# A change to a kernel

A Trainium2 kernel in Tile for eight cores. Each change is traced through the code before it is run; then its result is given, and at the end why.

## The inputs

From the reference program:

~~~python
D_MODEL = 2048
BATCH = 1
SEQ = 512
DEPTH = 1
CHUNK = 64
D_MIX = D_MODEL
SB_HEADS = 8
SB_HEAD_DIM = 128
SB_WIDTH = SB_HEADS * SB_HEAD_DIM
SB_BLOCK = 128
SG_GROUPS = 8
SG_WIDTH = D_MIX - SB_WIDTH
SG_GROUP_DIM = SG_WIDTH // SG_GROUPS
SG_BLOCK = 128
IN_WIDTH = 3 * SB_WIDTH + 2 * SG_WIDTH
PEER_HEADS = 8
PEER_N_KEYS = 128
PEER_N_EXPERTS = PEER_N_KEYS * PEER_N_KEYS
PEER_KEY_DIM = 128
PEER_TOPK = 16
PEER_TOKEN_BLOCK = 128
RMS_EPS = 1e-6
kernel_name = 'hybrid_stickbreak_gmlp_peer'
_drawn_inputs = setup_float32
def setup_float32(seed: int = 0) -> dict:
    key = jax.random.key(0)
    ks = jax.random.split(key, 16)
    f32 = jnp.float32
    nrm = lambda k, shape, scale: jax.random.normal(k, shape, f32) * scale
    gain = lambda k, shape: 1.0 + 0.02 * jax.random.normal(k, shape, f32)
    return {
        'x': jax.random.normal(ks[0], (BATCH, SEQ, D_MODEL), f32),
        'norm_mix': gain(ks[1], (DEPTH, D_MODEL)),
        'w_in': nrm(ks[2], (DEPTH, D_MODEL, IN_WIDTH), D_MODEL ** -0.5),
        'q_norm': gain(ks[3], (DEPTH, SB_HEAD_DIM)),
        'k_norm': gain(ks[4], (DEPTH, SB_HEAD_DIM)),
        'sg_norm': gain(ks[5], (DEPTH, SG_GROUPS, SG_GROUP_DIM)),
        'sg_w': nrm(ks[6], (DEPTH, SG_GROUPS, SG_BLOCK, SG_BLOCK), SG_BLOCK ** -0.5),
        'sg_b': 1.0 + 0.1 * jax.random.normal(ks[7], (DEPTH, SG_GROUPS, SG_BLOCK), f32),
        'out_norm_sb': gain(ks[8], (DEPTH, SB_WIDTH)),
        'out_norm_sg': gain(ks[9], (DEPTH, SG_WIDTH)),
        'w_out': nrm(ks[10], (DEPTH, D_MIX, D_MODEL), D_MIX ** -0.5),
        'norm_ffn': gain(ks[11], (DEPTH, D_MODEL)),
        'peer_w_query': nrm(ks[12], (DEPTH, D_MODEL, PEER_HEADS * 2 * PEER_KEY_DIM), D_MODEL ** -0.5),
        'peer_sub_keys': nrm(ks[13], (DEPTH, 2, PEER_N_KEYS, PEER_KEY_DIM), PEER_KEY_DIM ** -0.5),
        'peer_u': nrm(ks[14], (DEPTH, PEER_N_EXPERTS, D_MODEL), D_MODEL ** -0.5),
        'peer_v': nrm(ks[15], (DEPTH, PEER_N_EXPERTS, D_MODEL), PEER_HEADS ** -0.5),
    }
def setup_float32(seed=0):
    import zlib
    import numpy as np
    out = dict(_drawn_inputs(seed))
    spreads = {}
    factors = {'q_norm': 5.451,
     'k_norm': 5.368,
     'sg_norm': 4.2,
     'out_norm_sb': 3.449,
     'out_norm_sg': 3.451,
     'norm_ffn': 3.034}
    for name, (base, spread) in spreads.items():
        noise = np.random.default_rng([zlib.crc32(name.encode()), seed]).standard_normal(out[name].shape)
        drawn = base * np.exp(spread * noise) if base else spread * noise
        out[name] = __import__('jax').numpy.asarray(drawn.astype(out[name].dtype))
    for name, factor in factors.items():
        out[name] = (out[name] * factor).astype(out[name].dtype)
    return out
def setup_inputs():
    return {k: jnp.asarray(v).astype(jnp.bfloat16) for k, v in setup_float32(0).items()}
~~~

## The kernel

This version passes the check below. Parts that the changes do not touch are left out, as marked.

~~~python
from contextlib import ExitStack
import concourse.bass as bass
from concourse import mybir
from concourse.masks import make_identity
BF = mybir.dt.bfloat16
F32 = mybir.dt.float32
U32 = mybir.dt.uint32
AF = mybir.ActivationFunctionType
ALU = mybir.AluOpType
AX = mybir.AxisListType
GROUPS = [list(range(8))]
EPS = 1e-6
NEG = -3.0e38
KB = 1024
# ... lines 15 to 29 left out
def kernel(tc, ins, outs):
    nc = tc.nc
    out = outs[0]
    with ExitStack() as es:
        const = es.enter_context(tc.sbuf_pool(name="const", bufs=1))
        uvp = es.enter_context(tc.sbuf_pool(name="uvp", bufs=20))
        ph = es.enter_context(tc.sbuf_pool(name="ph", bufs=1))
        small = es.enter_context(tc.sbuf_pool(name="small", bufs=1))
        psb = es.enter_context(tc.psum_pool(name="psb", bufs=5))
        pst = es.enter_context(tc.psum_pool(name="pst", bufs=1))
        psu = es.enter_context(tc.psum_pool(name="psu", bufs=2))
        es.enter_context(tc.manual_schedule(engines={ET.PE, ET.DVE, ET.Activation}))
        def big(name):
            return psb.tile([128, 512], F32, name=name, tag="big")
        def tpb(name):
            return pst.tile([128, 1024], BF, name=name, tag="tp")
        def tpf(name):
            return pst.tile([128, 512], F32, name=name, tag="tp")
# ... lines 48 to 52 left out
        xt = [ph.tile([128, 4, 512], BF, name=f"x{c}", offset=c * 4 * KB) for c in range(4)]
        prow = const.tile([16, 128], BF, name="prow")
        prowq = const.tile([2, 128], BF, name="prowq")
        prows = const.tile([3, 128], BF, name="prows")
        nc.scalar.dma_start(out=prow[:], in_=ins["norm_mix"].rearrange("o (k p) -> (o k) p", p=128))
        win = []
        wn = ins["w_in"]
        for c in range(4):
            w_c = ph.tile([128, 4, 640], BF, name=f"win{c}", offset=40 * KB + c * 5 * KB)
            win.append(w_c)
        def load_w(c, s):
            src = wn[0, c * 512:(c + 1) * 512, bass.ds(pid * 128 + s * 1024, 128)]
            nc.sync.dma_start(out=win[c][:, :, s * 128:(s + 1) * 128], in_=src.rearrange("(k p) c -> p k c", p=128))
        for c in range(4):
            nc.sync.dma_start(out=xt[c][:], in_=ins["x"][0, :, c * 512:(c + 1) * 512].rearrange("(t p) c -> p t c", p=128))
# ... lines 68 to 71 left out
        for s_ in (4, 3, 2):
            for c in range(4):
                load_w(c, s_)
# ... lines 75 to 77 left out
        nfrow = const.tile([1, 256], BF, name="nfrow")
        nc.sync.dma_start(out=nfrow[:], in_=ins["norm_ffn"][:, :])
        sgb = const.tile([1, 128], BF, name="sgb")
        nc.sync.dma_start(out=sgb[:], in_=ins["sg_b"][0, :, :])
        sgw = const.tile([128, 128], BF, name="sgw")
        nc.sync.dma_start(out=sgw[:], in_=ins["sg_w"][0, 0, :, :])
        skey = const.tile([128, 2, 128], BF, name="skey")
        nc.sync.dma_start(out=skey[:], in_=ins["peer_sub_keys"][0].rearrange("s n k -> n s k"))
        x_own = const.tile([128, 4, 256], BF, name="x_own")
        nc.sync.dma_start(out=x_own[:], in_=ins["x"][0, :, bass.ds(pid * 256, 256)].rearrange("(t p) c -> p t c", p=128))
        def load_u(g, eng=None):
            us = uvp.tile([128, 2048], BF, name="us", tag="uv")
# ... lines 90 to 95 stand in the diff
        nc.sync.dma_start(out=omask[:], in_=zsel[:, bass.ds(pid, 8)])
        ident = const.tile([128, 128], BF, name="ident")
        make_identity(nc, ident[:])
        identf = const.tile([128, 128], F32, name="identf")
        make_identity(nc, identf[:])
        ones = const.tile([128, 128], BF, name="ones")
        nc.gpsimd.memset(ones[:], 1.0)
        onesf = const.tile([128, 128], F32, name="onesf")
        nc.gpsimd.memset(onesf[:], 1.0)
        negones = const.tile([128, 128], BF, name="negones")
        nc.gpsimd.memset(negones[:], -1.0)
# ... lines 107 to 115 stand in the diff
        nc.gpsimd.affine_select(out=maskneg[:], in_=zeros[:], pattern=[[1, 128]], compare_op=ALU.is_gt,
                                fill=-30000.0, base=0, channel_multiplier=-1)
        eps = const.tile([128, 1], F32, name="eps")
        nc.gpsimd.memset(eps[:], EPS)
        iota = const.tile([128, 128, 16], BF, name="iota")
        nc.gpsimd.iota(iota[:], pattern=[[1, 128], [0, 16]], base=0, channel_multiplier=0,
                       allow_small_or_imprecise_dtypes=True)
        iota16 = const.tile([128, 16, 64], BF, name="iota16")
        nc.gpsimd.iota(iota16[:], pattern=[[1, 16], [0, 64]], base=0, channel_multiplier=0,
                       allow_small_or_imprecise_dtypes=True)
        nc.scalar.preload_act_table_set("natural_log_exp_and_others")
        def rstd_act(dst, src, scale):
            nc.scalar.activation(dst, src, AF.Ln, scale=scale, bias=eps[:, 0:1])
            nc.scalar.activation(dst, dst, AF.Exp, scale=-0.5)
        def hilo(pay, src, o=512, n=4):
            nc.vector.tensor_copy(pay[:, o:o + n], src)
            nc.vector.tensor_tensor(out=pay[:, o + n:o + 2 * n], in0=src, in1=pay[:, o:o + n], op=ALU.subtract)
# ... lines 133 to 138 stand in the diff
        nc.vector.tensor_copy(gmix[:], gp[:, 0:16])
        ssx = sm([128, 16], "ssx")
        rsx = sm([128, 4], "rsx")
        junk = ph.tile([128, 512], BF, name="junk", offset=20 * KB)
        junk2 = ph.tile([128, 512], BF, name="junk2", offset=22 * KB)
# ... lines 144 to 154 stand in the diff
                for k in range(2):
                    kt = c * 4 + e * 2 + k
                    if e == 0:
                        nc.vector.tensor_scalar(out=hT[:, kt, :], in0=tp[:, k * 512:(k + 1) * 512],
                                                scalar1=gmix[:, kt:kt + 1], scalar2=None, op0=ALU.mult)
# ... lines 160 to 177 stand in the diff
            p = tpf(name + "P")
            for t in range(n):
                dg = pool(f"{name}dg{t}")
                nc.vector.tensor_scalar(out=dg[:], in0=identf[:], scalar1=col[:, t:t + 1], scalar2=None, op0=ALU.mult)
                nc.tensor.matmul(p[:, t * 128:(t + 1) * 128], onesf[:], dg[:], start=True, stop=True)
            nc.vector.tensor_copy(dst, p[:, 0:n * 128])
# ... lines 184 to 186 left out
        ust = [load_u(0), load_u(1)]
        for h in (1, 0):
            w = uvp.tile([128, 8, 256], BF, name="wo", tag="uv")
            nc.sync.dma_start(out=w[:], in_=ins["w_out"][0, h * 1024:(h + 1) * 1024, :].rearrange("(k p) c -> p k c", p=128))
            wo.insert(0, w)
        for h in range(2):
# ... lines 193 to 199 stand in the diff
            for _ in range(n):
                i = fills[0]
                if i >= 32:
                    break
                fills[0] += 1
                g, hf = i // 2, i % 2
                if hf == 0:
                    ut.append(uvp.tile([128, 16, 128], BF, name="ut", tag="uv"))
                if extra and i % 3 == 2:
                    tp = psb.tile([128, 1024], BF, name=f"ut{g}{hf}", tag="big")
                else:
                    tp = utp(f"ut{g}{hf}")
                for k in range(8):
                    kt = hf * 8 + k
                    nc.tensor.transpose(tp[:, k * 128:(k + 1) * 128], ust[g][:, kt * 128:(kt + 1) * 128], ident[:])
                got.append((tp, ut[g][:, hf * 8:(hf + 1) * 8, :].rearrange("p k e -> p (k e)"), hf))
            return got
        def fill_cp(got, engs):
            for (tp, dst, hf), e in zip(got, engs):
                if e == "A":
# ... lines 220 to 227 stand in the diff
        def wcol(kt, s, n=1):
            return win[kt // 4][:, kt % 4, s * 128:(s + n) * 128]
        with tc.sbuf_pool(name="att", bufs=1) as att:
            def projT(s_, name):
                p = big(name)
                for kt in range(16):
                    nc.tensor.matmul(p[:], wcol(kt, s_), hT[:, kt, :], start=kt == 0, stop=kt == 15)
                return p
            def projt(s_, name, ts=(0, 1, 2, 3), p=None):
                p = p or big(name)
                for t in ts:
                    for kt in range(16):
# ... lines 240 to 251 stand in the diff
            ksq = att.tile([128, 512], BF, name="ksq")
            nc.vector.tensor_tensor(out=qx[:], in0=qP[:], in1=rbx[:], op=ALU.mult)
            nc.scalar.activation(qsq[:], qx[:], AF.Square)
            nc.vector.tensor_tensor(out=kx[:], in0=kP[:], in1=rbx[:], op=ALU.mult)
            nc.scalar.activation(ksq[:], kx[:], AF.Square)
            gqk = const.tile([128, 2], F32, name="gqk")
            nc.vector.tensor_copy(gqk[:], gpq[:, 0:2])
            nc.vector.tensor_scalar(out=gqk[:, 0:1], in0=gqk[:, 0:1], scalar1=128.0 ** -0.5, scalar2=None, op0=ALU.mult)
            qms = tpf("qms")
            nc.tensor.matmul(qms[:], ones[:], qsq[:], start=True, stop=True)
            projt(4, "gP", (2,), gP)
            kms = psu.tile([128, 512], F32, name="kms", tag="utp")
            nc.tensor.matmul(kms[:], ones[:], ksq[:], start=True, stop=True)
            projt(4, "gP", (3,), gP)
            def qk2(qx_, ms, gain, name):
                rs = att.tile([128, 512], F32, name="qkrs", bufs=2)
                rstd_act(rs[:], ms[:], 1.0 / 128)
                dst = att.tile([128, 512], F32, name=name + "n")
                nc.vector.scalar_tensor_tensor(out=dst[:], in0=qx_[:], scalar=gain, in1=rs[:],
                                               op0=ALU.mult, op1=ALU.mult)
                return dst
            qn = qk2(qx, qms, gqk[:, 0:1], "q")
            kn = qk2(kx, kms, gqk[:, 1:2], "k")
            fl = fill_mm(1)
            z0 = big("z0")
# ... lines 277 to 286 stand in the diff
            nc.tensor.transpose(gp2[:, 0:3], prows[0:3, :], ident[0:3, 0:3])
            nc.tensor.transpose(gp2[:, 128:256], sgw[:], ident[:])
            nc.tensor.transpose(gp2[:, 256:384], skey[:, 0, :], ident[:])
            nc.tensor.transpose(gp2[:, 384:512], skey[:, 1, :], ident[:])
            bBp = psu.tile([128, 512], F32, name="bBp", tag="utp")
            nc.tensor.matmul(bBp[:, 0:128], ones[0:1, :], sgb[0:1, :], start=True, stop=True)
            nc.tensor.matmul(bBp[:, 128:384], ones[0:1, :], nfrow[0:1, :], start=True, stop=True)
            vP = projt(2, "vP")
            sph = [None] * 3
# ... lines 296 to 313 stand in the diff
                nc.vector.tensor_tensor(out=spl[i][:], in0=f[:], in1=sph[i][:], op=ALU.subtract)
            for i in range(3):
                nabs(i)
            vg = att.tile([128, 512], F32, name="vg")
            for t in range(4):
                nc.scalar.activation(vg[:, t * 128:(t + 1) * 128], gP[:, t * 128:(t + 1) * 128], AF.Gelu,
# ... lines 320 to 322 left out
            us_ = ph.tile([128, 512], F32, name="us_", offset=20 * KB)
            nc.vector.tensor_tensor(out=us_[:], in0=uP[:], in1=rbx[:], op=ALU.mult)
# ... lines 325 to 328 left out
            vsq = ph.tile([128, 512], F32, name="vsq", offset=22 * KB)
            nc.vector.tensor_tensor(out=vsq[:], in0=vg[:], in1=vg[:], op=ALU.mult)
            nc.vector.tensor_reduce(out=ssv[:], in_=vsq[:].rearrange("p (t c) -> p t c", t=4), axis=AX.X, op=ALU.add)
            gains = const.tile([128, 3], F32, name="gains")
            nc.vector.tensor_copy(gains[:], gp2[:, 0:3])
            sgwT = const.tile([128, 128], BF, name="sgwT")
            nc.vector.tensor_copy(sgwT[:], gp2[:, 128:256])
            nc.vector.memset(sgwT[64:128, 0:64], 0.0)
            rsv = sm([128, 4], "rsv")
            rstd_act(rsv[:], ssv[:], 1.0 / 128)
            skT = const.tile([128, 2, 128], BF, name="skT")
            nc.scalar.copy(skT[:].rearrange("p s n -> p (s n)"), gp2[:, 256:512])
            bB = const.tile([128, 384], F32, name="bB")
            nc.scalar.copy(bB[:], bBp[:, 0:384])
            softp(2)
            vb = att.tile([128, 4, 128], BF, name="vb")
            nc.vector.tensor_tensor(out=vb[:], in0=vg[:].rearrange("p (t c) -> p t c", t=4),
                                    in1=rsv[:].unsqueeze(2).to_broadcast([128, 4, 128]), op=ALU.mult)
            hv = [[sph[1][:, 0:512], spl[1][:, 0:512]], [sph[0][:, 0:384], spl[0][:, 0:384]],
                  [sph[2][:, 0:256], spl[2][:, 0:256]], [sph[0][:, 384:512], spl[0][:, 384:512]]]
            wj = [None] * 4
# ... lines 350 to 356 stand in the diff
                                         skip_group_check=True)
                for p in range(2):
# ... lines 359 to 373 stand in the diff
                                           in0=mP[:].rearrange("p (t c) -> p t c", t=4), scalar=gains[:, 0:1],
                                           in1=bB[:, 0:128].unsqueeze(1).to_broadcast([128, 4, 128]),
                                           op0=ALU.mult, op1=ALU.add)
            nc.vector.tensor_tensor(out=ysg[:], in0=ysg[:], in1=uT[:], op=ALU.mult)
# ... lines 378 to 384 stand in the diff
                sp = tpf(name + "ss")
                for t in range(4):
                    nc.tensor.matmul(sp[:, t:t + 1], sq[:, t * 128:(t + 1) * 128], ones[:, 0:1], start=True, stop=True)
# ... lines 388 to 397 stand in the diff
            ysg_all = ph.tile([128, 8, 520], BF, name="sgall", offset=60 * KB)
            ysb_all = ph.tile([128, 8, 520], BF, name="sball", offset=69 * KB)
            with tc.collective(replica_groups=GROUPS, shared_outs=[ysg_all[:], ysb_all[:]], sems=2) as cc:
                i0 = cc.remote_dma_broadcast_einops(ysg_all[:], pay_sg[:], remote_sem=cc.sems[0], repeat="R p f -> S p R f")
                i1 = cc.remote_dma_broadcast_einops(ysb_all[:], pay_sb[:], remote_sem=cc.sems[1], repeat="R p f -> S p R f")
# ... lines 403 to 409 stand in the diff
                rstd_act(rs[:], rs[:], 1.0 / 1024)
                return rs
            rs_sg = ystat(ysg_all, "rssg")
            xP = []
            x1t = ph.tile([128, 4, 256], F32, name="x1t", offset=24 * KB)
            for t in range(4):
                p = big(f"xP{t}")
                xP.append(p)
# ... lines 418 to 420 left out
                nc.vector.scalar_tensor_tensor(out=x1t[:, t, :], in0=p[:, 0:256], scalar=rs_sg[:, t:t + 1],
                                               in1=x_own[:, t, :], op0=ALU.mult, op1=ALU.add)
            rs_sb = ystat(ysb_all, "rssb")
            x1 = const.tile([128, 4, 256], BF, name="x1")
# ... lines 425 to 431 left out
            def x1_el(t):
                x1f = ph.tile([128, 256], F32, name=f"x1f{t}", offset=28 * KB + t * KB)
                nc.vector.scalar_tensor_tensor(out=x1f[:], in0=xP[t][:, 256:512], scalar=rs_sb[:, t:t + 1],
                                               in1=x1t[:, t, :], op0=ALU.mult, op1=ALU.add)
                xg = ph.tile([128, 256], BF, name=f"xg{t}", offset=32 * KB + t * 512)
                nc.vector.tensor_tensor(out=xg[:], in0=x1f[:], in1=bB[:, 128:384], op=ALU.mult)
                xgs[t] = xg
                jk = ph.tile([128, 256], BF, name=f"jk{t}", offset=34 * KB + t * 512)
                nc.scalar.activation(jk[:], x1f[:], AF.Square, accum_out=ss2[:, t:t + 1])
# ... lines 441 to 443 left out
            def x1_tr(t):
                hf, i = t // 2, t % 2
                for j in range(2):
                    nc.tensor.transpose(h2p[hf][:, j * 256 + i * 128:j * 256 + (i + 1) * 128],
                                        xgs[t][:, j * 128:(j + 1) * 128], ident[:])
            def x1_pay(hf):
                pay = ph.tile([128, 516], BF, name=f"h2pay{hf}", offset=36 * KB + hf * 2 * KB)
                hilo(pay, ss2[:, 2 * hf:2 * hf + 2], 512, 2)
                nc.vector.tensor_copy(pay[:, 0:512], h2p[hf][:, 0:512])
                h2pay.append(pay)
# ... lines 454 to 467 left out
            h2 = [ph.tile([128, 8, 516], BF, name=f"h2{hf}", offset=hf * 8256) for hf in range(2)]
            with tc.collective(replica_groups=GROUPS, shared_outs=[h[:] for h in h2], sems=2) as cc:
                inc = [cc.remote_dma_broadcast_einops(h2[hf][:], h2pay[hf][:], remote_sem=cc.sems[hf],
                                                      repeat="R p f -> S p R f") for hf in range(2)]
                for hf in range(2):
                    cc.wait_inc(cc.sems[hf], inc[hf], acquire=[h2[hf][:]])
            fill("VAVAV", True)
        kts = [(r, j) for r in range(8) for j in range(2)]
        h2s = ph.tile([128, 16, 512], BF, name="h2s", offset=60 * KB)
        with tc.sbuf_pool(name="gb", bufs=1) as gb:
            qa = [big("qa0"), big("qa1")]
            rs2 = sm([128, 4], "rs2")
            def h2stat(hf):
                hs = slice(2 * hf, 2 * hf + 2)
                sumhilo(rs2[:, hs], h2[hf], 512, 2)
                rstd_act(rs2[:, hs], rs2[:, hs], 1.0 / 2048)
                rb = gb.tile([128, 256], BF, name=f"rb{hf}")
                return hs, rb
            def qmm(hf, m):
# ... lines 487 to 494 stand in the diff
            qhi = [ph.tile([128, 512], BF, name=f"qhi{m}", offset=56 * KB + m * KB) for m in range(2)]
            qlo = [ph.tile([128, 512], BF, name=f"qlo{m}", offset=58 * KB + m * KB) for m in range(2)]
            qsq = [ph.tile([128, 512], BF, name=f"qsq{m}", offset=21 * KB + m * KB) for m in range(2)]
# ... lines 498 to 512 stand in the diff
            act = ph.tile([128, 16, 512], BF, name="act", offset=24 * KB)
            def ustage(g, hooks=()):
                ap_ = big(f"a{g}")
                for i in range(16):
                    for at, fn in hooks:
                        if at == i:
                            fn()
                    nc.tensor.matmul(ap_[:], ut[g][:, i, :], h2s[:, i, :], start=i == 0, stop=i == 15)
                nc.scalar.activation(act[:, g, :], ap_[:], AF.Gelu)
# ... lines 522 to 534 stand in the diff
                    nc.tensor.matmul(ssqP[:, t:t + 1], qsq[m][:, t * 128:(t + 1) * 128], ones[:, 0:1],
                                     start=m == 0, stop=m == 1)
            ssq = sm([128, 4], "ssq")
            nc.scalar.copy(ssq[:], ssqP[:, 0:4])
            sc = sm([128, 4], "sc")
# ... lines 540 to 546 stand in the diff
            for m in range(2):
                for t in range(4):
                    s_in = sP[m][:, t * 128:(t + 1) * 128]
                    wk = gb.tile([128, 128], F32, name="wk", bufs=2)
# ... lines 551 to 555 left out
            tib = gb.tile([128, 2, 64], BF, name="tib")
            nc.vector.tensor_copy(tib[:], ti[:].rearrange("p m t k -> p m (t k)"))
            cand = ph.tile([128, 4, 16, 16], F32, name="cand", offset=16896)
            nc.vector.tensor_tensor(out=cand[:], in0=tv[:, 0, :, :].unsqueeze(3).to_broadcast([128, 4, 16, 16]),
                                    in1=tv[:, 1, :, :].unsqueeze(2).to_broadcast([128, 4, 16, 16]), op=ALU.add)
            cv = gb.tile([128, 4, 16], F32, name="cv")
            ci = gb.tile([128, 4, 16], U32, name="ci")
            for t in range(4):
                c_in = cand[:, t, :, :].rearrange("p a b -> p (a b)")
                wk2 = gb.tile([128, 256], F32, name="wk2", bufs=2)
# ... lines 566 to 569 left out
                nc.vector.max_index(out=ci[:, t, 8:16], in_max=cv[:, t, 8:16], in_values=wk2[:])
            trip = gb.tile([128, 3, 64], BF, name="trip")
            gd = gb.tile([128, 4, 16], F32, name="gd")
            nc.vector.tensor_tensor(out=sc[:], in0=sc[:], in1=rs2[:], op=ALU.mult)
# ... lines 574 to 580 stand in the diff
            nc.vector.tensor_tensor(out=trip[:, 2, :].rearrange("p (t k) -> p t k", t=4), in0=gd[:],
                                    in1=gz[:].unsqueeze(2).to_broadcast([128, 4, 16]), op=ALU.mult)
            ab2 = gb.tile([128, 2, 64], U32, name="ab2")
# ... lines 584 to 586 left out
            abb = gb.tile([128, 2, 64], BF, name="abb")
            nc.vector.tensor_copy(abb[:], ab2[:])
            for m in range(2):
                eq = gb.tile([128, 16, 64], BF, name="eq")
# ... lines 591 to 593 left out
                pr_ = ph.tile([128, 4, 16, 16], BF, name=f"pr{m}", offset=56 * KB + m * 2 * KB)
                nc.vector.tensor_tensor(out=pr_[:], in0=eqv,
                                        in1=tib[:, m, :].rearrange("p (t a) -> p t a", t=4).unsqueeze(2).to_broadcast([128, 4, 16, 16]),
                                        op=ALU.mult)
# ... lines 598 to 605 stand in the diff
                for q in range(q0, q0 + qn_):
                    for t in range(4):
                        o = (q - q0) * 512 + t * 128
                        nc.tensor.transpose(tr[0:16, o:o + 128], trip[:, q, t * 16:(t + 1) * 16], ident[:])
# ... lines 610 to 617 stand in the diff
                                                     src[:].rearrange("p s q t -> p s (q t)"),
                                                     remote_sem=cc.sems[0], rearrange="R k S t -> S (R k) t")
                cc.wait_inc(cc.sems[0], inc, acquire=[rec[:]])
            gs = ph.tile([128, 128, 64], BF, name="gs", offset=40 * KB)
            for c in range(4):
                oh2 = gb.tile([128, 128, 16], BF, name="oh2", bufs=2)
                oh1 = gb.tile([128, 128, 16], BF, name="oh1", bufs=2)
# ... lines 625 to 629 left out
                nc.vector.tensor_tensor(out=oh1[:], in0=oh1[:],
                                        in1=rec[:, 2, tsl].unsqueeze(1).to_broadcast([128, 128, 16]), op=ALU.mult)
                def gchunk(b, c=c, oh1=oh1, oh2=oh2):
                    gp4 = psu.tile([128, 512], F32, name=f"gp{c}{b}", tag="utp")
                    for i in range(4):
                        t = b * 4 + i
                        nc.tensor.matmul(gp4[:, i * 128:(i + 1) * 128], oh2[:, :, t], oh1[:, :, t], start=True, stop=True)
                    t0 = c * 16 + b * 4
# ... lines 638 to 644 stand in the diff
                    grec[:].rearrange("p r g t -> p r (g t)"),
# ... lines 646 to 652 stand in the diff
                v_g = uvp.tile([128, 2048], BF, name="vt", tag="uv")
                nc.sync.dma_start(out=v_g[:], in_=ins["peer_v"][0, g * 128:(g + 1) * 128, :])
                vt.append(v_g)
            for g in range(16):
                nc.vector.tensor_tensor(out=act[:, g, :].rearrange("p (r t) -> p r t", r=8),
# ... lines 658 to 676 stand in the diff
                part = ph.tile([128, 8, w], BF, name=f"part{t}{c0}", offset=base)
                subs = []
                a = c0
                while a < c1:
                    n = min(512, c1 - a)
                    o = (a - c0) // 8
                    subs.append((a, n, o))
                    op = big(f"o{t}{a}")
                    for g in range(16):
                        nc.tensor.matmul(op[:, 0:n], act[:, g, t * 128:(t + 1) * 128], vt[g][:, a:a + n],
                                         start=g == 0, stop=g == 15)
                    f = n // 8
                    for i in range(n // 256):
                        b = a // 256 + i
                        ns = 256 // f
                        nc.vector.scalar_tensor_tensor(
                            out=part[:, ns * i:ns * (i + 1), o:o + f],
                            in0=x1[:, t, :].rearrange("p (s f) -> p s f", f=f),
                            scalar=omask[:, 7 - b:8 - b],
                            in1=op[:, i * 256:(i + 1) * 256].rearrange("p (s f) -> p s f", f=f),
                            op0=ALU.mult, op1=ALU.add)
                    if a in after:
# ... lines 699 to 713 stand in the diff
~~~

## The check

Each version is built for the chip and then run in the instruction-level simulator with its race detector on. The run must end, and the outputs must be finite and agree with the reference within bounds. A version can fail by a data race, a semaphore race, a deadlock, NaN or inf, wrong values, a read of memory that it has not written, or a refusal by the build. The simulator fills memory that was never written with NaN and refuses most reads of bytes that still belong to an earlier tile. Tile gives a tile its slot at its first write; tiles of one tag take their slots in the order in which the code first writes them, while other ready work may be reordered; a deadlock over slots is found when the kernel is built.

## Change 1, to the kernel above

~~~diff
--- before.py
+++ after.py
@@ -90,6 +90,8 @@
             (eng or nc.sync).dma_start(out=us[:], in_=ins["peer_u"][0, g * 128:(g + 1) * 128, :])
             return us
         zsel = const.tile([128, 15], F32, name="zsel")
+        warm = const.tile([128, 512], BF, name="warm")
+        nc.vector.memset(warm[:], 0.0)
         nc.vector.memset(zsel[:], 0.0)
         nc.vector.memset(zsel[:, 7:8], 1.0)
         omask = const.tile([128, 8], F32, name="omask")
@@ -107,9 +109,6 @@
         negtri = const.tile([128, 128], BF, name="negtri")
         nc.gpsimd.affine_select(out=negtri[:], in_=negones[:], pattern=[[-1, 128]], compare_op=ALU.is_ge,
                                 fill=0.0, base=0, channel_multiplier=1)
-        strict = const.tile([128, 128], F32, name="strict")
-        nc.gpsimd.affine_select(out=strict[:], in_=onesf[:], pattern=[[1, 128]], compare_op=ALU.is_gt,
-                                fill=0.0, base=0, channel_multiplier=-1)
         zeros = const.tile([128, 128], BF, name="zeros")
         nc.gpsimd.memset(zeros[:], 0.0)
         maskneg = const.tile([128, 128], BF, name="maskneg")
@@ -133,6 +132,9 @@
         def sumhilo(dst, allv, o=512, n=4):
             v = allv[:, :, o:o + 2 * n].rearrange("p r (h t) -> p t h r", h=2)
             nc.vector.tensor_reduce(out=dst, in_=v, axis=AX.XY, op=ALU.add)
+        wP = tpf("wP")
+        for _ in range(7):
+            nc.tensor.matmul(wP[:], warm[:, 0:128], warm[:], start=True, stop=True)
         gp = tpb("gp")
         nc.tensor.transpose(gp[:, 0:16], prow[0:16, :], ident[0:16, 0:16])
         gmix = const.tile([128, 16], F32, name="gmix")
@@ -144,11 +146,17 @@
         hT = ph.tile([128, 16, 512], BF, name="hT", offset=24 * KB)
         qP = big("qP")
         kP = big("kP")
-        for c in range(4):
+        def xtr(c):
+            for t in range(4):
+                acc = ssx[:, c * 4 + t:c * 4 + t + 1]
+                if t % 2 == 0:
+                    nc.vector.scalar_tensor_tensor(out=junk2[:], in0=xt[c][:, t, :], scalar=1.0, in1=xt[c][:, t, :],
+                                                   op0=ALU.mult, op1=ALU.mult, accum_out=acc)
+                else:
+                    nc.scalar.activation(junk[:], xt[c][:, t, :], AF.Square, accum_out=acc)
             for e in range(2):
                 tp = utp(f"xT{c}{e}")
                 for k in range(2):
-                    kt = c * 4 + e * 2 + k
                     for t in range(4):
                         nc.tensor.transpose(tp[:, k * 512 + t * 128:k * 512 + t * 128 + 128],
                                             xt[c][:, t, (e * 2 + k) * 128:(e * 2 + k + 1) * 128], ident[:])
@@ -160,18 +168,16 @@
                     else:
                         nc.scalar.activation(hT[:, kt, :], tp[:, k * 512:(k + 1) * 512], AF.Copy,
                                              scale=gmix[:, kt:kt + 1])
-            for t in range(4):
-                acc = ssx[:, c * 4 + t:c * 4 + t + 1]
-                if t % 2 == 0:
-                    nc.vector.scalar_tensor_tensor(out=junk2[:], in0=xt[c][:, t, :], scalar=1.0, in1=xt[c][:, t, :],
-                                                   op0=ALU.mult, op1=ALU.mult, accum_out=acc)
-                else:
-                    nc.scalar.activation(junk[:], xt[c][:, t, :], AF.Square, accum_out=acc)
-            for s_, p in ((0, qP), (1, kP)):
-                for k in range(4):
-                    kt = c * 4 + k
-                    nc.tensor.matmul(p[:], win[c][:, k, s_ * 128:(s_ + 1) * 128], hT[:, kt, :],
-                                     start=kt == 0, stop=kt == 15)
+        def xmm(c, s_, p):
+            for k in range(4):
+                kt = c * 4 + k
+                nc.tensor.matmul(p[:], win[c][:, k, s_ * 128:(s_ + 1) * 128], hT[:, kt, :], start=kt == 0, stop=kt == 15)
+        xtr(0)
+        for c in range(4):
+            xmm(c, 0, qP)
+            if c < 3:
+                xtr(c + 1)
+            xmm(c, 1, kP)
         nc.vector.tensor_reduce(out=rsx[:], in_=ssx[:].rearrange("p (c t) -> p t c", c=4), axis=AX.X, op=ALU.add)
         rstd_act(rsx[:], rsx[:], 1.0 / 2048)
         def bcast_rows(dst, col, n, pool, name):
@@ -193,7 +199,7 @@
             w = uvp.tile([128, 8, 256], BF, name="wq", tag="uv")
             nc.sync.dma_start(out=w[:], in_=ins["peer_w_query"][0, h * 1024:(h + 1) * 1024, :].rearrange("(k p) c -> p k c", p=128))
             wq.append(w)
-        ust += [load_u(g) for g in range(2, 9)]
+        ust += [load_u(g) for g in range(2, 7)]
         fills = [0]
         def fill_mm(n, extra=False):
             got = []
@@ -220,8 +226,6 @@
                     nc.scalar.copy(dst, tp[:])
                 else:
                     nc.vector.tensor_copy(dst, tp[:])
-                if hf == 1 and len(ust) < 16:
-                    ust.append(load_u(len(ust), nc.scalar))
         def fill(engs, extra=False):
             for e in engs:
                 fill_cp(fill_mm(1, extra), e)
@@ -240,12 +244,11 @@
                         nc.tensor.matmul(p[:, t * 128:(t + 1) * 128], hT[:, kt, t * 128:(t + 1) * 128], wcol(kt, s_),
                                          start=kt == 0, stop=kt == 15)
                 return p
-            gP = projt(4, "gP", (0,))
             rbx = ph.tile([128, 512], F32, name="rbx", offset=17 * KB)
             bcast_rows(rbx[:], rsx, 4, lambda nm: att.tile([128, 128], F32, name=nm, tag="dgx", bufs=4), "rbx")
             gpq = utp("gpq")
             nc.tensor.transpose(gpq[:, 0:2], prowq[0:2, :], ident[0:2, 0:2])
-            projt(4, "gP", (1,), gP)
+            gP = projt(4, "gP", (0, 1))
             qx = ph.tile([128, 512], F32, name="qx", offset=12 * KB)
             kx = ph.tile([128, 512], F32, name="kx", offset=14 * KB)
             qsq = att.tile([128, 512], BF, name="qsq")
@@ -277,10 +280,11 @@
             z13 = big("z13")
             z2 = psu.tile([128, 512], F32, name="z2", tag="utp")
             zv = [z0[:, 0:512], z13[:, 0:384], z2[:, 0:256], z13[:, 384:512]]
-            grp = [(z13, 512, ((0, 128), (384, 512))), (z0, 512, ((0, 128),)), (z2, 256, ((0, 128),))]
+            grp = [(z13, 512), (z0, 512), (z2, 256)]
             for j in (3, 1, 0, 2):
                 nc.tensor.matmul(zv[j], kn[:, j * 128:(j + 1) * 128], qn[:, j * 128:512], start=j != 1, stop=True,
                                  skip_group_check=j == 1)
+                nc.tensor.matmul(zv[j][:, 0:128], ident[:], maskneg[:], start=False, stop=True, skip_group_check=True)
             fill_cp(fl, "V")
             uP = projT(3, "uP")
             gp2 = tpb("gp2")
@@ -296,18 +300,16 @@
             spl = [None] * 3
             ab = [None] * 3
             def nabs(i):
-                z_, n, _ = grp[i]
+                z_, n = grp[i]
                 ab[i] = ph.tile([128, n], F32, name=f"ab{i}", offset=i * 2 * KB)
                 nc.scalar.activation(ab[i][:], z_[:, 0:n], AF.Abs)
                 nc.scalar.activation(ab[i][:], ab[i][:], AF.Exp, scale=-1.0)
                 nc.scalar.activation(ab[i][:], ab[i][:], AF.Ln, bias=1.0)
             def softp(i):
-                z_, n, diag = grp[i]
+                z_, n = grp[i]
                 f = ph.tile([128, n], F32, name=f"sp{i}", offset=6 * KB + i * 2 * KB)
                 nc.vector.scalar_tensor_tensor(out=f[:], in0=z_[:, 0:n], scalar=0.0, in1=ab[i][:],
                                                op0=ALU.max, op1=ALU.add)
-                for a, b in diag:
-                    nc.vector.tensor_tensor(out=f[:, a:b], in0=f[:, a:b], in1=strict[:], op=ALU.mult)
                 sph[i] = att.tile([128, n], BF, name=f"sph{i}")
                 spl[i] = att.tile([128, n], BF, name=f"spl{i}")
                 nc.vector.tensor_copy(sph[i][:], f[:])
@@ -350,7 +352,6 @@
             def mass(j):
                 n = 512 - 128 * j
                 z_ = zv[j]
-                nc.tensor.matmul(z_[:, 0:128], ident[:], maskneg[:], start=False, stop=False, skip_group_check=True)
                 for jj in range(3, j, -1):
                     for p in range(2):
                         nc.tensor.matmul(z_[:, 128 * (jj - j):n], negones[:], hv[jj][p], start=False, stop=False,
@@ -359,15 +360,15 @@
                     nc.tensor.matmul(z_[:, 0:n], negtri[:], hv[j][p], start=False, stop=p == 1, skip_group_check=True)
                 wj[j] = att.tile([128, n], BF, name=f"w{j}")
                 nc.scalar.activation(wj[j][:], z_[:, 0:n], AF.Exp)
-            mP = big("mP")
-            for t in range(4):
-                nc.tensor.matmul(mP[:, t * 128:(t + 1) * 128], vb[:, t, :], sgwT[:], start=True, stop=True)
-            mass(3)
-            mass(2)
             vv = att.tile([128, 512], BF, name="vv")
             for t in range(4):
                 nc.scalar.activation(vv[:, t * 128:(t + 1) * 128], vP[:, t * 128:(t + 1) * 128], AF.Copy,
                                      scale=rsx[:, t:t + 1])
+            mass(3)
+            mass(2)
+            mP = big("mP")
+            for t in range(4):
+                nc.tensor.matmul(mP[:, t * 128:(t + 1) * 128], vb[:, t, :], sgwT[:], start=True, stop=True)
             mass(1)
             ysg = att.tile([128, 512], F32, name="ysg")
             nc.vector.scalar_tensor_tensor(out=ysg[:].rearrange("p (t c) -> p t c", t=4),
@@ -378,7 +379,10 @@
             def pay_y(src, gain, name):
                 pay = att.tile([128, 520], BF, name=name + "pay")
                 sq = att.tile([128, 512], BF, name=name + "ysq")
-                nc.scalar.activation(sq[:], src, AF.Square)
+                if name == "sg":
+                    nc.gpsimd.tensor_tensor(out=sq[:], in0=src, in1=src, op=ALU.mult)
+                else:
+                    nc.scalar.activation(sq[:], src, AF.Square)
                 nc.vector.tensor_scalar(out=pay[:, 0:512], in0=src, scalar1=gain, scalar2=None, op0=ALU.mult)
                 return pay, sq
             def pay_ss(pay, sq, name):
@@ -388,10 +392,10 @@
                 hilo(pay, sp[:, 0:4])
             pay_sg, sq_sg = pay_y(ysg[:], gains[:, 2:3], "sg")
             mass(0)
-            pay_ss(pay_sg, sq_sg, "sg")
             yP = big("yP")
             for j in range(4):
                 nc.tensor.matmul(yP[:, j * 128:512], vv[:, j * 128:(j + 1) * 128], wj[j][:], start=j == 0, stop=j == 3)
+            pay_ss(pay_sg, sq_sg, "sg")
             pay_sb, sq_sb = pay_y(yP[:], gains[:, 1:2], "sb")
             fl = fill_mm(2)
             pay_ss(pay_sb, sq_sb, "sb")
@@ -403,7 +407,7 @@
                 cc.wait_inc(cc.sems[0], i0, acquire=[ysg_all[:]])
                 cc.wait_inc(cc.sems[1], i1, acquire=[ysb_all[:]])
             fill_cp(fl, "VA")
-            fill("VVAVA", True)
+            fill("VVAV", True)
             def ystat(allv, name):
                 rs = sm([128, 4], name)
                 sumhilo(rs[:], allv)
@@ -487,8 +491,8 @@
                 for i, (r, j) in enumerate(kts):
                     nc.tensor.matmul(qa[m][:, hf * 256:(hf + 1) * 256], wq[(2 * r + j) // 8][:, (2 * r + j) % 8, m * 128:(m + 1) * 128],
                                      h2[hf][:, r, j * 256:(j + 1) * 256], start=i == 0, stop=i == 15)
-            def h2scale(hf, rb):
-                for r in range(8):
+            def h2scale(hf, rb, r0, r1):
+                for r in range(r0, r1):
                     nc.vector.tensor_tensor(out=h2s[:, 2 * r:2 * r + 2, hf * 256:(hf + 1) * 256],
                                             in0=h2[hf][:, r, 0:512].rearrange("p (j t) -> p j t", j=2),
                                             in1=rb[:].unsqueeze(1).to_broadcast([128, 2, 256]), op=ALU.mult)
@@ -498,15 +502,23 @@
             def qsplit(m):
                 nc.scalar.copy(qhi[m][:], qa[m][:])
                 nc.vector.tensor_tensor(out=qlo[m][:], in0=qa[m][:], in1=qhi[m][:], op=ALU.subtract)
-            for hf in range(2):
-                qmm(hf, 0)
-                hs, rb = h2stat(hf)
-                bcast_rows(rb[:], rs2[:, hs], 2,
-                           lambda nm: gb.tile([128, 128], F32, name=nm, tag="dg2", bufs=2), f"rb{hf}")
-                if hf == 1:
-                    qsplit(0)
-                qmm(hf, 1)
-                h2scale(hf, rb)
+            def rbcast(hf, hs, rb):
+                return bcast_rows(rb[:], rs2[:, hs], 2,
+                                  lambda nm: gb.tile([128, 128], F32, name=nm, tag="dg2", bufs=4), f"rb{hf}")
+            qmm(0, 0)
+            hs0, rb0 = h2stat(0)
+            rbcast(0, hs0, rb0)
+            for g in range(7, 16):
+                ust.append(load_u(g, nc.scalar))
+            qmm(0, 1)
+            h2scale(0, rb0, 0, 4)
+            hs1, rb1 = h2stat(1)
+            rbcast(1, hs1, rb1)
+            h2scale(0, rb0, 4, 8)
+            qmm(1, 0)
+            h2scale(1, rb1, 0, 8)
+            qsplit(0)
+            qmm(1, 1)
             qsplit(1)
             for m in range(2):
                 nc.scalar.activation(qsq[m][:], qa[m][:], AF.Square)
@@ -522,13 +534,14 @@
             def fa():
                 fill("A")
             sP = [big("s1P"), big("s2P")]
-            for m in range(2):
+            def score(m):
                 for t in range(4):
                     for i, q_ in enumerate((qhi[m], qlo[m])):
                         nc.tensor.matmul(sP[m][:, t * 128:(t + 1) * 128], q_[:, t * 128:(t + 1) * 128], skT[:, m, :],
                                          start=i == 0, stop=i == 1)
-                if m == 0:
-                    fill("V")
+            score(0)
+            fill("A")
+            score(1)
             ssqP = tpf("ssqP")
             for t in range(4):
                 for m in range(2):
@@ -540,7 +553,7 @@
             nc.vector.tensor_tensor(out=sc[:], in0=rs2[:], in1=rs2[:], op=ALU.mult)
             nc.vector.tensor_tensor(out=sc[:], in0=sc[:], in1=ssq[:, 0:4], op=ALU.mult)
             rstd_act(sc[:], sc[:], 1.0 / 256)
-            for g in range(4):
+            for g in range(3):
                 ustage(g, ((0, fa), (5, fa), (10, fa)))
             tv = gb.tile([128, 2, 4, 16], F32, name="tv")
             ti = gb.tile([128, 2, 4, 16], U32, name="ti")
@@ -574,7 +587,8 @@
             nc.vector.tensor_tensor(out=gd[:], in0=cv[:], in1=cv[:, :, 0:1].to_broadcast([128, 4, 16]), op=ALU.subtract)
             nc.vector.tensor_tensor(out=gd[:], in0=gd[:], in1=sc[:].unsqueeze(2).to_broadcast([128, 4, 16]), op=ALU.mult)
             nc.scalar.activation(gd[:], gd[:], AF.Exp)
-            ustage(4, ((0, fa), (5, fa), (10, fa)))
+            for g in range(3, 5):
+                ustage(g, ((0, fa), (5, fa), (10, fa)))
             gz = sm([128, 4], "gz")
             nc.vector.tensor_reduce(out=gz[:], in_=gd[:], axis=AX.X, op=ALU.add)
             nc.vector.reciprocal(gz[:], gz[:])
@@ -598,8 +612,6 @@
                 with nc.allow_low_precision("integers below 128 are exact in bf16"):
                     nc.vector.tensor_reduce(out=trip[:, m, :].rearrange("p (t k) -> p t k", t=4), in_=pr_[:],
                                             axis=AX.X, op=ALU.add)
-            ustage(5, ((0, fa), (5, fa), (10, fa)))
-            ustage(6)
             src = gb.tile([16, 8, 3, 64], BF, name="src")
             for q0, qn_ in ((0, 2), (2, 1)):
                 tr = tpb(f"tr{q0}")
@@ -610,8 +622,7 @@
                 for q in range(q0, q0 + qn_):
                     nc.vector.tensor_copy(src[:, :, q, :],
                                           tr[0:16, (q - q0) * 512:(q - q0 + 1) * 512].rearrange("p (s t) -> p s t", s=8))
-            ustage(7)
-            ustage(8)
+            ustage(5, ((0, fa), (5, fa), (10, fa)))
             rec = gb.tile([128, 3, 64], BF, name="rec")
             with tc.collective(replica_groups=GROUPS, shared_outs=[rec[:]], sems=1) as cc:
                 inc = cc.remote_dma_broadcast_einops(rec[:].rearrange("p q t -> p (q t)"),
@@ -638,7 +649,7 @@
                     dst = gs[:, :, t0:t0 + 4].rearrange("p i t -> p t i")
                     srcv = gp4[:].rearrange("p (t i) -> p t i", t=4)
                     nc.scalar.copy(dst, srcv)
-                ustage(9 + c, [(4 * b, lambda b=b: gchunk(b)) for b in range(4)])
+                ustage(6 + c, [(4 * b, lambda b=b: gchunk(b)) for b in range(4)])
             grec = ph.tile([128, 8, 16, 64], BF, name="grec", offset=0)
             with tc.collective(replica_groups=GROUPS, shared_outs=[grec[:]], sems=1) as cc:
                 inc = cc.remote_dma_broadcast_einops(
@@ -646,7 +657,7 @@
                     gs[:].rearrange("p (s g) t -> p s (g t)", s=8),
                     remote_sem=cc.sems[0], rearrange="R p S f -> S p R f")
                 cc.wait_inc(cc.sems[0], inc, acquire=[grec[:]])
-            for g in range(13, 16):
+            for g in range(10, 16):
                 ustage(g)
             vt = []
             for g in range(16):
@@ -658,19 +669,31 @@
                                         in0=act[:, g, :].rearrange("p (r t) -> p r t", r=8),
                                         in1=grec[:, :, g, :], op=ALU.mult)
             pend = []
-            def finish_piece():
-                t, c0, subs, w, base, rcv = pend.pop(0)
-                oc = ph.tile([128, w], BF, name=f"oc{t}{c0}", offset=56 * KB + t * 512 + c0 // 4)
-                with nc.allow_low_precision("summed in fp32, rounded once"):
-                    nc.vector.tensor_reduce(out=oc[:], in_=rcv[:].rearrange("p r f -> p f r"), axis=AX.X, op=ALU.add)
-                orow = ph.tile([128, 8, w], BF, name=f"orow{t}{c0}", offset=40 * KB + base)
-                with tc.collective(replica_groups=GROUPS, shared_outs=[orow[:]], sems=1) as cc:
-                    inc = cc.remote_dma_broadcast_einops(orow[:], oc[:], remote_sem=cc.sems[0], repeat="R p f -> S p R f")
-                    cc.wait_inc(cc.sems[0], inc, acquire=[orow[:]])
-                for a, n, o in subs:
-                    nc.sync.dma_start(
-                        out=out[0, t * 128:(t + 1) * 128, a:a + n].rearrange("p (s f) -> p s f", s=8),
-                        in_=orow[:, :, o:o + n // 8])
+            def finish_piece(n=1):
+                group = [pend.pop(0) for _ in range(n)]
+                rows = []
+                for t, c0, subs, w, base, rcv in group:
+                    oc = ph.tile([128, w], BF, name=f"oc{t}{c0}", offset=56 * KB + t * 512 + c0 // 4)
+                    with nc.allow_low_precision("summed in fp32, rounded once"):
+                        nc.vector.tensor_reduce(out=oc[:], in_=rcv[:].rearrange("p r f -> p f r"), axis=AX.X, op=ALU.add)
+                    rows.append((oc, ph.tile([128, 8, w], BF, name=f"orow{t}{c0}", offset=40 * KB + base)))
+                with tc.collective(replica_groups=GROUPS, shared_outs=[o[:] for _, o in rows], sems=n) as cc:
+                    inc = [cc.remote_dma_broadcast_einops(o[:], oc[:], remote_sem=sem, repeat="R p f -> S p R f")
+                           for (oc, o), sem in zip(rows, cc.sems)]
+                    for (oc, o), sem, i in zip(rows, cc.sems, inc):
+                        cc.wait_inc(sem, i, acquire=[o[:]])
+                for (t, c0, subs, w, base, rcv), (oc, orow) in zip(group, rows):
+                    for a, m, o in subs:
+                        nc.sync.dma_start(
+                            out=out[0, t * 128:(t + 1) * 128, a:a + m].rearrange("p (s f) -> p s f", s=8),
+                            in_=orow[:, :, o:o + m // 8])
+            def send_pieces(ps_):
+                with tc.collective(replica_groups=GROUPS, shared_outs=[p[-1][:] for p in ps_], sems=len(ps_)) as cc:
+                    inc = [cc.remote_dma_broadcast_einops(p[-1][:], p[0][:], remote_sem=sem, rearrange="R p S f -> S p R f")
+                           for p, sem in zip(ps_, cc.sems)]
+                    for p, sem, i in zip(ps_, cc.sems, inc):
+                        cc.wait_inc(sem, i, acquire=[p[-1][:]])
+                pend.extend(p[1:] for p in ps_)
             def piece(t, c0, c1, after=()):
                 w = (c1 - c0) // 8
                 base = (t % 2) * 4 * KB + c0 * 2
@@ -699,15 +722,10 @@
                         finish_piece()
                     a += n
                 rcv = ph.tile([128, 8, w], BF, name=f"rcv{t}{c0}", offset=8 * KB + base)
-                with tc.collective(replica_groups=GROUPS, shared_outs=[rcv[:]], sems=1) as cc:
-                    inc = cc.remote_dma_broadcast_einops(rcv[:], part[:], remote_sem=cc.sems[0], rearrange="R p S f -> S p R f")
-                    cc.wait_inc(cc.sems[0], inc, acquire=[rcv[:]])
-                pend.append((t, c0, subs, w, base, rcv))
-            piece(0, 0, 2048)
-            piece(1, 0, 2048, (0,))
-            piece(2, 0, 2048, (0,))
-            piece(3, 0, 1024, (0,))
-            piece(3, 1024, 1792, (1024,))
-            piece(3, 1792, 2048)
-            while pend:
-                finish_piece()
+                return (part, t, c0, subs, w, base, rcv)
+            send_pieces([piece(0, 0, 2048)])
+            send_pieces([piece(1, 0, 2048, (0,))])
+            send_pieces([piece(2, 0, 2048, (0,))])
+            send_pieces([piece(3, 0, 1024, (0,))])
+            send_pieces([piece(3, 1024, 1792, (1024,)), piece(3, 1792, 2048)])
+            finish_piece(2)
~~~

### Trace

1. The hunks, in order.
 - Adds `warm` (1 KiB in `const`) with a VectorE memset; removes `strict` (512 B).
 - Adds `wP`, tag `tp`, with 7 matmuls.
 - Splits the x loop into `xtr`/`xmm`, touching `utp`, `hT`, `qP`, `kP`, `ssx`.
 - First `us` loads go from `range(2, 9)` to `range(2, 7)`; the reload in `fill_cp` is removed.
 - `gP` is opened after `gpq`.
 - The mask matmul moves from `mass` to just after z; `softp` loses `diag`.
 - `vv` and `mP` swap around `mass(3)`/`mass(2)`; the sg square moves to GpSimd; `pay_ss` sg goes after yP.
 - `fill("VVAVA")` becomes `fill("VVAV")`.
 - `h2scale` gets a range; `dg2` bufs go 2 to 4; `us7..15` load on the scalar queue.
 - `score(m)` with `fill("A")`; ustage calls move.
 - `finish_piece(n)` and `send_pieces`.

2. `warm` and `wP`. `nc.vector.memset(warm[:], 0.0)` writes all 512 columns before `warm[:, 0:128]` is read. The output is 512 fp32, one bank. Tag `tp` has one slot; `gp` takes it after the seven matmuls, with no reader of `wP` to wait for. Every one has `start=True`, so no stale bits matter.

3. x loop. c=0: `xtr(0)` fills hT 0..3, then `xmm(0,0,qP)` starts kt=0. Then `xtr(1)`, `xmm(0,1,kP)`; middle c=2: `xmm(2,0)` reads kt 8..11, written by `xtr(2)` in trip 1; last c=3: kt 12..15, stop at 15. qP and kP are separate tiles in separate banks, so `first_mm` of one leaves the other. `kt` in `xtr` is set in the retained copy loop. All 16 `ssx` columns are written before the reduce.

4. Mask. Does the earlier mask break the bank shared by j=3 and j=1? j=3 has `start=j != 1` True: it clears the z13 bank and sets columns 384:512. The mask on `zv[3][:, 0:128]` adds there. j=1 with start False finds bits clear at 0:384 and overwrites, then its mask adds. The Trainium skill's PSUM page gives exactly this: without `first_mm`, add where the bit is set and overwrite where clear. Masked z near -30000: Abs, Exp(-30000)=0, Ln(1)=0, max(z,0)=0, so f=0, which the product with `strict` gave. `grp` is now unpacked as pairs in both users.

5. gP in two columns groups at once: `projt(4, "gP", (0, 1))` finishes t=0 at kt=15 before t=1 starts. Later t=2, t=3 clear bits of finished columns only, not data.

6. Psb slots (5): qP, kP, gP, z0, z13; uP and vP reuse qP and kP after qx, kx. mP needs one more: gP is freed by the Gelu into `vg`, which precedes `vb`, an input of mP. yP can take uP's slot after `us_`. No circle. `vv` reads vP and rsx, both earlier.

7. GpSimd square: `nc.gpsimd.tensor_tensor(out=sq[:], in0=src, in1=src` runs only for "sg", where src is `ysg`, an SBUF tile. The sb call, whose src is PSUM `yP`, stays on ScalarE. So the ban on GpSimd in PSUM is met.

8. uv slots (20). Do nine loads on the ACT queue block? First: us0,1, wo 2, wq 2, us2..6 = 11. Printed fills before the loads: `fill_mm(1)` 1, `fill_mm(2)` 2, "VVAV" 4, "VAVAV" 5 = 12, i=0..11, so ut0..5 allocated and us0..5 consumed. wo is used up by xP. Live: us6, wq 2, ut 6 = 9; nine more make 18. ut6 makes at most 19, then us6 is freed. Each later g takes one and frees one; wq goes after qmm(1,1). No deadlock. `ust[6]` exists for i=12; `ust[7]` from i=14 is loaded by then.

9. Do the fills still reach 32? `fill_mm` stops only at `i >= 32`; each call makes one half of a `ut` tile. Passing code: 1+2+5+5=13, "V" 1, ustage 0..3 with three `fa` 12, ustage(4) 3, ustage(5) 3: total 32 exactly. After: 1+2+4+5=12, `fill("A")` 1 gives 13, ustage 0..2 give 9 (22), ustage 3 and 4 give 6 (28), ustage(5) gives 3 (31). `ustage(6 + c, ...)` hooks only `gchunk`; `range(10, 16)` has no hooks. Last fill is i=30: g=15, hf=0, which writes `ut[15][:, 0:8, :]`. The half with i=31 is never copied.

10. The reader: `ustage(15)` runs `for i in range(16)` with `ut[g][:, i, :]`. Trips 0..7 read written bytes; trip 8 reads `ut[15][:, 8, :]`, which no printed line wrote; the slot may hold an older tile's bytes. Lines 454 to 467 and a few others in the stretch are left out; a fill there would close this. None is printed, and the printed count of the passing code lands on 32.

11. rb part. `qmm(1,0)` starts in qa0's bank after `qmm(0,0)` ended, data kept. rb0 is written by `rbcast(0)` before `h2scale(0,..)`; ranges 0..4 and 4..8 cover r 0..7. `qsplit(0)` follows `qmm(1,0)`.

12. Space. `ph` ends at 70656+8320=78976; uvp 81920; printed const with warm 18688; small about 400. gb: rb 1024, dg2 2048, wk 1024, tib/cv/ci 768, wk2 2048, trip 384, gd 256, ab2 512, abb 256, eq 2048, src 3072, oh 16384, rec 384, tv/ti 1024 = 31232. Total 211216 against about 212,800. The att phase: dgx 2048, qsq/ksq 2048, qkrs 4096, qn/kn 4096, sph/spl 5120, vg 2048, vb 1024, w 2560, vv 1024, ysg 2048, pays and squares about 4160 = 30272, total 210256. Unseen tiles could tighten it, but the printed ones fit.

13. ustage order: 0-2, 3-4, 5, 6-9, 10-15, each g once. Big slots while sP holds two: three remain.

14. Pieces. pend after piece 0 has one entry; piece 1 pops it at a=0; piece(3,1024,..) pops (3,0) at a=1024; then two are sent and `finish_piece(2)` pops both. Bases 6144 and 7680; the first part is 8·96·2=1536 bytes, ending at 7680, so they touch without overlap. Each has its own semaphore from `cc.sems`.

15. Weighing: the only printed failure is the missing thirty-second fill, certain on every schedule if no left-out line fills. It would be met when TensorE reads the second half of `ut[15]`. Slots, banks and the mask close. The forecast is a read of memory not written, with the left-out lines as the doubt.

Verdict before the run: it reads memory that it has not written, or goes out of bounds (chance of passing: 37 in 100).

### Result

The version read memory that it had not written, or went out of bounds.

~~~text
concourse.bass_interp.WorkerFailure: Worker process crashed during simulation: 1 (exit code 1), 2 (exit code 1), 3 (exit code 1), 4 (exit code 1), 5 (exit code 1), 6 (exit code 1), 7 (exit code 1), 8 (exit code 1)
Worker 1 raised RuntimeError: Attempt to read data for sbuf tensor ut_1587 (id: 192) accessed memory that's potentially conflicting with
- us_1043 (line 89, id: 142)
(The other workers' errors are in this exception's `raised`, and on stderr.)
~~~

## Trying a fix

Steps 9 and 10 found it: 31 fills leave `ut[15][:, 8:16, :]` unwritten, and the message's refused read of `ut_1587` over bytes of `us_1043`, the `load_u` tile, is likely `ustage(15)` at trip 8. Fill i=31 must be supplied before it; `ustage(5)` adds it without raising slot use at the nine loads.

~~~diff
--- before.py
+++ after.py
@@ -623,5 +623,5 @@
                     nc.vector.tensor_copy(src[:, :, q, :],
                                           tr[0:16, (q - q0) * 512:(q - q0 + 1) * 512].rearrange("p (s t) -> p s t", s=8))
-            ustage(5, ((0, fa), (5, fa), (10, fa)))
+            ustage(5, ((0, fa), (5, fa), (10, fa), (15, fa)))
             rec = gb.tile([128, 3, 64], BF, name="rec")
             with tc.collective(replica_groups=GROUPS, shared_outs=[rec[:]], sems=1) as cc:
~~~

The printed fills become 12 + 1 + 9 + 6 + 4 = 32, so both halves of every `ut` tile are written before their stage. `us` 15 is already needed by fill 30, and the new fill takes no new `uv` slot. Its transposes use a `utp` bank apart from the open group of `ap_`, as the other hooks do. A second fault in the later pieces or collectives may have been hidden, which is the main doubt. Chance of passing: 85 in 100.

The patched version passed the check.

The run confirms that one more fill before `ustage(15)` cures the fault; the patched version was not run on a chip. It does not prove the count of fills in the left-out lines. The patch keeps every hunk of the change and gives up only the fill-free tail of `ustage(5)`: eight transposes now stand before its last matmul. By the count, restoring the dropped "A" in `fill("VVAV", True)` would also bring the total to 32.

## Why change 1 failed

The rule is that a tile must be written in full before a matmul walks all of it: 16 `ut` tiles in two halves need 32 fills. The kernel before change 1 made exactly 32 by its printed calls, and that exact total protected the second half of `ut[15]`. The change drops one letter of a fill string and regroups the stages without making the fill up.

By the code a chip would be harmed too (not run): the matmul would multiply by leftover bytes instead of the transposed `peer_u` block for kt 8 to 15, giving wrong activations for the last 128 of the 2048 experts whose rows each core loads.

The trace in hindsight. The forecast was right, and steps 9 and 10 decided it. One clause of step 9 is false: "each call makes one half of a `ut` tile" holds for `fill_mm(1)` only, since `fill_mm(2)` makes two; its sums count that call as 2 and stand. Step 10 is true. The recount confirms 12 fills before the scalar loads, 18 live uv slots after them, and totals of 211216 and 210256 bytes. Step 10 left lines 454 to 467 open; the failure and the pass with one added fill show that no unseen fill made up the count. Steps 12 and 15 also rested on unseen tiles or lines. The patched version adds one fill and keeps the rest of the change, so the mask, piece and slot doubts closed in steps 4, 8 and 14 gave no failure there.

To carry over. When a change moves or drops calls that draw on one shared counter, such as `fills`, add up every remaining call and compare the total with what the last reader needs, here 32 halves for 16 tiles. A guard like `if i >= 32: break` hides a surplus but not a shortfall.
